# A change to a kernel

A Trainium2 kernel in Tile for eight cores. Each change is traced through the code before it is run; then its result is given, and at the end why.

## The inputs

From the reference program:

~~~python
D_MODEL = 1024
BATCH = 1
SEQ = 1024
DEPTH = 1
ML_H = 4
ML_HD = D_MODEL // 8
ML_W = ML_H * ML_HD
ML_CONV = 4
ML_CHUNK = 64
ATT_H = 8
ATT_KV = 2
ATT_HD = 64
ATT_W = ATT_H * ATT_HD
WINDOW = 128
ATT_BLOCK = WINDOW
ROPE_THETA = 10000.0
MIX_W = ML_W + ATT_W
IN_COLS = 4 * ML_W + 2 * ML_H + ATT_W + 2 * ATT_KV * ATT_HD
D_FF = 2816
FFN_CONV = 3
N_MOD = 6
RMS_EPS = 1e-6
kernel_name = "hybrid_mlstm_swa_convffn_layer"
_drawn_inputs = setup_float32
def setup_float32(seed: int = 0) -> dict:
    key = jax.random.key(0)
    ks = jax.random.split(key, 24)
    f32 = jnp.float32
    nrm = lambda k, shp, s: jax.random.normal(k, shp, f32) * s
    gain = lambda k, shp: 1.0 + 0.05 * jax.random.normal(k, shp, f32)
    L = DEPTH
    f_bias = jnp.linspace(3.0, 6.0, ML_H, dtype=f32)[None, :] + nrm(ks[7], (L, ML_H), 0.1)
    return {
        "x": nrm(ks[0], (BATCH, SEQ, D_MODEL), 1.0),
        "c": nrm(ks[1], (BATCH, D_MODEL), 1.0),
        "w_ada": nrm(ks[2], (L, D_MODEL, N_MOD * D_MODEL), 0.5 * D_MODEL ** -0.5),
        "b_ada": nrm(ks[3], (L, N_MOD * D_MODEL), 0.02),
        "pre_mix_g": gain(ks[4], (L, D_MODEL)),
        "w_in": nrm(ks[5], (L, D_MODEL, IN_COLS), D_MODEL ** -0.5),
        "ml_conv_w": nrm(ks[6], (L, ML_CONV, 2 * ML_W), ML_CONV ** -0.5),
        "ml_conv_b": nrm(ks[8], (L, 2 * ML_W), 0.02),
        "ml_i_b": nrm(ks[9], (L, ML_H), 0.1),
        "ml_f_b": f_bias,
        "ml_norm_g": gain(ks[10], (L, ML_H, ML_HD)),
        "attn_sinks": nrm(ks[11], (L, ATT_H), 1.0),
        "attn_norm_g": gain(ks[12], (L, ATT_W)),
        "w_out": nrm(ks[13], (L, MIX_W, D_MODEL), MIX_W ** -0.5),
        "post_mix_g": gain(ks[14], (L, D_MODEL)),
        "pre_ffn_g": gain(ks[15], (L, D_MODEL)),
        "w_up": nrm(ks[16], (L, D_MODEL, 2 * D_FF), D_MODEL ** -0.5),
        "ffn_conv_w": nrm(ks[17], (L, FFN_CONV, 2 * D_FF), FFN_CONV ** -0.5),
        "ffn_conv_b": nrm(ks[18], (L, 2 * D_FF), 0.02),
        "w_down": nrm(ks[19], (L, D_FF, D_MODEL), D_FF ** -0.5),
        "post_ffn_g": gain(ks[20], (L, D_MODEL)),
    }
def setup_float32(seed=0):
    import zlib
    import numpy as np
    out = dict(_drawn_inputs(seed))
    spreads = {}
    factors = {'pre_mix_g': 3.941,
     'ml_conv_b': 64.0,
     'ml_i_b': 200.0,
     'ml_norm_g': 7.908,
     'attn_sinks': 22.9,
     'attn_norm_g': 4.366,
     'post_mix_g': 4.058,
     'pre_ffn_g': 2.942,
     'ffn_conv_b': 7.449,
     'post_ffn_g': 4.208}
    for name, (base, spread) in spreads.items():
        noise = np.random.default_rng([zlib.crc32(name.encode()), seed]).standard_normal(out[name].shape)
        drawn = base * np.exp(spread * noise) if base else spread * noise
        out[name] = __import__('jax').numpy.asarray(drawn.astype(out[name].dtype))
    for name, factor in factors.items():
        out[name] = (out[name] * factor).astype(out[name].dtype)
    return out
def setup_inputs():
    return {k: jnp.asarray(v).astype(jnp.bfloat16) for k, v in setup_float32(0).items()}
~~~

## The kernel

This version passes the check below. Parts that the changes do not touch are left out, as marked.

~~~python
import math
import numpy as np
import ml_dtypes
import concourse.bass as bass
from concourse import mybir
from concourse.replica_groups import get_dma_mask_from_physical, logical_to_physical_core_id
BF = mybir.dt.bfloat16
F32 = mybir.dt.float32
I32 = mybir.dt.int32
ET = mybir.EngineType
OP = mybir.AluOpType
AF = mybir.ActivationFunctionType
AX = mybir.AxisListType
NEG = -1e30
EPS = 1e-6
LN_S = math.log(0.25 / math.sqrt(128.0))
def input_shard_spec():
    return {
        "w_down": (None, "hbm", None),
        "w_ada": (None, ("core_a", "core_b", "hbm"), None),
        "c": (None, ("core_a", "core_b", "hbm")),
    }
def _consts():
# ... lines 24 to 51 left out
    return kt.reshape(1024, 532), bfc.astype(ml_dtypes.bfloat16)
def _peer(arm, r):
    ph = logical_to_physical_core_id(arm.logical - arm.logical % 8 + r, 0)
    me = int(arm) % 128
    return dict(pid=ph % 8, routing_id=arm.pa.rid, dma_engine_mask=get_dma_mask_from_physical(me, ph))
def _from(arm, r):
    ph = logical_to_physical_core_id(arm.logical - arm.logical % 8 + r, 0)
    return bin(get_dma_mask_from_physical(ph, int(arm) % 128)).count("1")
def kernel(tc, ins, outs):
# ... lines 61 to 65 left out
    V, S, G, T = nc.vector, nc.scalar, nc.gpsimd, nc.tensor
    dep = mybir.DependencyInfo(mybir.DependencyClass.Sync, mybir.DependencyReason.DATA)
    def x2d(n):
        a = ins[n]
        return a.rearrange("o a b -> (o a) b")
    with tc.sbuf_pool(name="sb", bufs=1) as sb, tc.psum_pool(name="ps", bufs=1) as ps:
        def st(shape, dt, name, tag=None):
            return sb.tile(shape, dt, name=name, tag=tag or name)
        def pt(shape=(128, 512), dt=F32, tag="b", bufs=4, name="pb"):
            return ps.tile(list(shape), dt, name=name, tag=tag, bufs=bufs)
        def rsqrt(y, x, bias, scale=1.0):
            t = sb.tile([128, 4], F32, name="lt", tag="lt", bufs=2)[:, 0:x.shape[1]]
            S.activation(t, x, AF.Ln, bias=bias, scale=scale)
            S.activation(y, t, AF.Exp, scale=-0.5)
# ... lines 80 to 84 left out
        hxp = st([128, 8, 130], BF, "hxp")
        yr = st([128, 1024], BF, "yr")
        gath = st([128, 2, 7, 512], BF, "gath")
# ... lines 88 to 94 left out
        crow = st([128, 128], BF, "crow")
# ... lines 96 to 101 left out
        hxo = st([128, 8, 130], BF, "hxo")
# ... lines 103 to 107 left out
        V.memset(zr[:], 0.0)
# ... lines 109 to 111 left out
        for i in range(4):
            V.memset(Sx[i][:], 0.0)
        def ld(t, src, eng=None):
            return (eng or nc.sync).dma_start(out=t, in_=src)
        with tc.manual_schedule(engines={ET.PE, ET.Activation, ET.DVE, ET.Pool, ET.SP}), \
             tc.collective(replica_groups=[list(range(8))],
                           shared_outs=[mod1[:], mod2[:], stall[:], hxp[:], halo1[:], halo2[:], yr[:], gath[:]],
                           sems=9) as cx:
            s_m1, s_m2, s_st, s_h, s_halo, s_y, s_o0, s_o1, s_loc = cx.sems
            A_ = nc.scalar
# ... lines 122 to 157 left out
            def bulk(t, src):
                d = ld(t, src)
                if len(chain) >= 3:
                    tc.add_manual_dep(d.ins, chain[-3].ins.name, dep, reason="pace")
                chain.append(d)
            wi = {}
            def load_wi(nm, lo, n):
                t = st([128, 8, n], BF, "wi_" + nm)
                wi[nm] = t
                for i in range(n // 256):
                    bulk(t[:, :, i * 256:(i + 1) * 256], win[:, :, lo + i * 256:lo + (i + 1) * 256])
            def load_main():
                load_wi("v", 1024, 512)
                for d in chain:
                    tc.add_manual_dep(d.ins, m1mm.ins.name, dep, reason="pace")
                ld(kt[:, 0:148], d_kt[bass.ds(pid * 128, 128), 0:148])
                load_wi("k", 512, 512)
                ld(kt[:, 148:532], d_kt[bass.ds(pid * 128, 128), 148:532])
                load_wi("kv", 2568, 256)
                load_wi("a", 2056, 512)
                load_wi("q", 0, 512)
            def load_main2():
                n0 = len(chain)
                load_wi("o", 1536, 512)
                for m in smc:
                    tc.add_manual_dep(chain[n0].ins, m.ins.name, dep, reason="pace")
                for i in range(2):
                    bulk(wa2[:, i * 2048:(i + 1) * 2048], wada[:, 2048 + i * 2048:4096 + i * 2048])
                for i in (2, 3, 0, 1):
                    bulk(wo[:, 2 * i:2 * i + 2, :], wov[:, 2 * i:2 * i + 2, :])
# ... lines 188 to 192 left out
            def load_wu(j, tag):
                n = 256 if j < 5 else 128
                t = st([128, 8, 2, n], BF, f"wu{j}", tag)
                wu[j] = t
                for gv in range(2):
                    bulk(t[:, :, gv, :], wupv[:, :, bass.ds(cc_ * 1408 + gv * 2816 + j * 256, n)])
            wd = {}
            wdv = x2d("w_down").rearrange("(k p) n -> p k n", p=128)
            def load_wd(j, tag):
                n = 4 if j < 2 else 3
                t = st([128, 4, 1024], BF, f"wd{j}", tag)
                wd[j] = t
                for i in range(0, n, 2):
                    m = min(n, i + 2)
                    bulk(t[:, i:m, :], wdv[:, 4 * j + i:4 * j + m, :])
            pw = pt(tag="y")
            def fill(t, n):
                for _ in range(n):
                    T.matmul(t, warm[:, 0:128], warm[:], start=True, stop=True)
            def warmup(n):
                fill(pw[:], n)
            warmup(5)
# ... lines 215 to 222 left out
            for j in range(16):
                mm = T.matmul(pm[:, j:j + 1], wa1[:, j * 128:(j + 1) * 128], cact[:], start=True, stop=True)
                m1mm = m1mm or mm
# ... lines 226 to 233 left out
            ld(crC[16:24, :], rows("post_ffn_g"), G)
            cx.wait_inc(s_m1, inc, acquire=[mod1[:]])
            ssx = st([128, 2], F32, "ssx")
            rx = st([128, 2], F32, "rx")
# ... lines 238 to 251 left out
            warmup(2)
            pcc = pt(dt=BF, shape=(128, 1024), tag="y")
            T.transpose(pcc[:, 0:48], crow[0:48, :], ident[0:48, 0:48])
            ccol = st([128, 48], F32, "ccol")
            V.tensor_copy(ccol[:], pcc[:, 0:48])
            dq = st([128, 32, 128], BF, "dq", "S8")
            def build_dq(tiles, eng):
                for i in tiles:
                    for tap in range(4):
                        c_ = tap * 8 + i
                        if eng is G:
                            G.tensor_tensor(dq[:, c_, :], ident, ccol[:, c_:c_ + 1].to_broadcast([128, 128]), OP.mult)
                        else:
                            V.tensor_scalar_mul(dq[:, c_, :], ident, ccol[:, c_:c_ + 1])
            AB1 = st([128, 16], F32, "AB1")
# ... lines 267 to 270 left out
            def x_t(xs_):
                for k4 in range(2):
                    ph = pt(dt=BF, shape=(128, 1024))
                    for kk in range(4):
                        k = 4 * k4 + kk
                        T.transpose(ph[:, kk * 128:(kk + 1) * 128], xs_[:, k * 128:(k + 1) * 128], ident)
                    phs.append(ph)
            x_t(xso)
            hT = st([128, 8, 256], BF, "hT", "S4")
            def h_evac(own):
                for kk in range(4):
                    for k4 in range(2):
                        k = 4 * k4 + kk
                        dst = hT[:, k, own * 128:own * 128 + 128]
                        src = phs[(0 if own else 2) + k4][:, kk * 128:(kk + 1) * 128]
                        if k4 == 0:
                            V.tensor_scalar(dst, src, AB1[:, 8 + k:9 + k], AB1[:, k:k + 1], OP.mult, OP.add)
                        else:
                            S.activation(dst, src, AF.Identity, bias=AB1[:, k:k + 1], scale=AB1[:, 8 + k:9 + k])
# ... lines 290 to 317 left out
            wie = st([128, 8, 132], BF, "pre")
            def qk_proj(base, jps=(0, 1)):
                for jp in jps:
                    pu = pt(shape=(128, 2, 256))
                    for jj in range(2):
                        j = 2 * jp + jj
                        for k in range(8):
                            T.matmul(pu[:, jj, 0:131], wi["q" if base == 0 else "k"][:, k, j * 128:(j + 1) * 128], hT[:, k, 125:256], start=k == 0, stop=k == 7)
                    i = base + 2 * jp
                    (S.copy if jp else V.tensor_copy)(wie[:, i:i + 2, 0:131], pu[:, :, 0:131])
            def qk_conv(base, mm_only=False):
                pq_ = pt(shape=(128, 4, 128))
                for j in range(4):
                    i = base + j
                    T.matmul(pq_[:, j, :], crow[:], ident[:, 32 + i:33 + i].to_broadcast([128, 128]), start=True, stop=False)
                    for tap in range(4):
                        T.matmul(pq_[:, j, :], dq[:, tap * 8 + i, :], wie[:, i, tap:tap + 128], start=False, stop=tap == 3)
                if mm_only:
                    return pq_
                qk_silu(base, pq_)
            thq = []
            def qk_silu(base, pq_, both=True):
                th = sb.tile([128, 4, 128], F32, name="th", tag="rp1", bufs=1)
                S.activation(th[:], pq_[:], AF.Tanh, scale=0.5)
                if both:
                    V.scalar_tensor_tensor(qkT[:, base:base + 4, :], th[:], 1.0, pq_[:], OP.add, OP.mult)
                else:
                    thq.append(th)
            def gate_cols():
                pT_ = pt(tag="y")
                id4 = identf[0:4, 0:4]
                T.matmul(pT_[:, 12:16], Mr[:, 127:128].to_broadcast([4, 128]), id4, start=True, stop=True)
                T.matmul(pT_[:, 16:20], Fr[:, 127:128].to_broadcast([4, 128]), id4, start=True, stop=True)
                T.transpose(pT_[:, 0:4], ar[:], id4)
                T.transpose(pT_[:, 4:8], Mr[:], id4)
                T.transpose(pT_[:, 8:12], Fr[:], id4)
                return pT_
# ... lines 355 to 361 left out
            GC = st([128, 20], F32, "GC")
# ... lines 363 to 375 left out
            def kv_proj(i):
                for k in range(8):
                    T.matmul(pkv[:, i, :], hT[:, k, i * 128:(i + 1) * 128], wi["kv"][:, k, :], start=k == 0, stop=k == 7)
# ... lines 379 to 395 left out
            def load_frow():
                for tap in range(3):
                    for gv in range(2):
                        i = (tap * 2 + gv) * 11
                        ld(frow[i:i + 11, :], fcw[tap:tap + 1, bass.ds(ccg * 1408 + gv * 2816, 1408)].rearrange("o (k p) -> (o k) p", p=128), G)
                for gv in range(2):
                    i = 66 + gv * 11
                    ld(frow[i:i + 11, :], ins["ffn_conv_b"][:, bass.ds(ccg * 1408 + gv * 2816, 1408)].rearrange("o (k p) -> (o k) p", p=128), G)
# ... lines 404 to 410 left out
            for arm in tc.SwitchCoreId([ET.Pool], n=128):
                me = arm.logical % 8
                n = sum(_from(arm, r) for r in range(me))
                if n:
                    cx.wait_inc(s_st, n, acquire=[stall[:]])
            qr = st([128, 4, 2, 64], BF, "qr")
            kr = st([128, 2, 2, 64], BF, "kr")
            S.copy(va[:, :, :, 0:64], pkv[:, :, 128:256].rearrange("p t (h d) -> p t h d", h=2))
            t1 = sb.tile([128, 2, 2, 64], F32, name="rp1", tag="rp1", bufs=1)
            t2 = sb.tile([128, 2, 2, 64], F32, name="rp2", tag="rp2", bufs=1)
# ... lines 421 to 427 left out
            for g in range(2):
# ... lines 429 to 431 left out
                t1 = sb.tile([128, 4, 64], F32, name="rq1", tag=f"rq1{g}", bufs=1)
                t2 = sb.tile([128, 4, 64], F32, name="rq2", tag=f"rq2{g}", bufs=1)
# ... lines 434 to 446 left out
            def masks():
                for p in range(2):
                    for g in range(2):
                        pb = pt(shape=(128, 2, 256), tag="y")
                        psc[p, g] = pb
                        T.matmul(pb[:], ident, am[:].unsqueeze(1).to_broadcast([128, 2, 256]), start=True, stop=False)
            DT = st([128, 4, 128], BF, "DT")
# ... lines 454 to 489 left out
            def carry_i(j, eng):
                q_ = sb.tile([128, 4, 128], BF, name="qs", tag="qs", bufs=7)
                eng.tensor_tensor(q_[:], ident.unsqueeze(1).to_broadcast([128, 4, 128]), Ax[:, :, j:j + 1].to_broadcast([128, 4, 128]), OP.mult)
                qs[j] = q_
# ... lines 494 to 514 left out
            def soft(p):
                for g in range(2):
                    for ii in range(2):
                        i = 2 * p + ii
                        S.activation(pr[:, g, i, :], psc[p, g][:, ii, :], AF.Exp, bias=nm[:, g, i:i + 1], scale=0.125)
            def p_t(i, en, pp=None):
                pp = pp if pp is not None else pt(dt=BF, shape=(128, 1024), tag="y")
                for g in range(2):
                    for kb in range(2):
                        T.transpose(pp[:, (g * 2 + kb) * 128:(g * 2 + kb + 1) * 128], pr[:, g, i, kb * 128:(kb + 1) * 128], ident)
                (S.copy if en is S else V.tensor_copy)(pTs[:, i, :, :, :].rearrange("p g k t -> p (g k t)"), pp[:, 0:512])
# ... lines 526 to 538 left out
            def o_mm(ks):
                for k in ks:
                    T.matmul(po[:], hT[:, k, 128:256], wi["o"][:, k, :], start=k == 0, stop=k == 7)
# ... lines 542 to 554 left out
            minc = cx.remote_dma_broadcast_einops(mod2[:], m2p[:], remote_sem=s_m2, repeat="R p f -> S p R f")
            cx.wait_inc(s_m2, minc, acquire=[mod2[:]])
            poa = [pt(shape=(128, 4, 128), tag="y") for _ in range(2)]
            for g in range(2):
# ... lines 559 to 585 left out
            ssa = st([128, 1], F32, "ssa")
# ... lines 587 to 594 left out
            for i in range(2):
                (S.copy if i else V.tensor_copy)(cst[:, 2 * i:2 * i + 2, :], pCs[i][:, :, 0:129])
# ... lines 597 to 601 left out
            py = [pt(tag="y") for _ in range(2)]
# ... lines 603 to 606 left out
            AB2 = st([128, 32], F32, "AB2")
            def out_half(hf):
                for jp, en in ((0, V), (1, S)):
                    pth = pt(dt=BF, shape=(128, 1024))
                    for j in range(2):
                        k = hf * 4 + jp * 2 + j
                        T.transpose(pth[:, j * 128:(j + 1) * 128], hcat[:, k, :], ident)
                    for j in range(2):
                        k = hf * 4 + jp * 2 + j
                        if jp == 0:
                            V.tensor_scalar_mul(hcT[:, k, :], pth[:, j * 128:(j + 1) * 128], ccol[:, 40 + k:41 + k])
                        else:
                            S.mul(hcT[:, k, :], pth[:, j * 128:(j + 1) * 128], ccol[:, 40 + k:41 + k])
            def out_mm(hf):
                for j in range(4):
                    k = hf * 4 + j
                    for nb in range(2):
                        T.matmul(py[nb][:], hcT[:, k, :], wo[:, k, nb * 512:(nb + 1) * 512], start=k == 4, stop=k == 3)
# ... lines 625 to 648 left out
            T.transpose(pc2[0:32, 0:128], AB2[:], identf)
            m2b = st([32, 128], BF, "m2b")
            S.copy(m2b[:], pc2[0:32, 0:128])
            def gain_rows(gi, base, tag, cp):
                gb = st([128, 1024], BF, f"G{gi}")
                for nb in range(2):
                    pgb = pt(tag=tag)
                    for j in range(4):
                        r = base + nb * 4 + j
                        T.matmul(pgb[:, j * 128:(j + 1) * 128], ident[0:32, r:r + 1].to_broadcast([32, 128]), m2b[:], start=True, stop=True)
                    cps.append((cp, gb[:, nb * 512:(nb + 1) * 512], pgb[:]))
                G12.append(gb)
            G12 = []
            cps = []
            gain_rows(0, 0, "b", S.copy)
            gain_rows(1, 24, "y", V.tensor_copy)
            for cp, o_, i_ in cps[0:2]:
                cp(o_, i_)
# ... lines 667 to 671 left out
            for cp, o_, i_ in cps[2:4]:
                cp(o_, i_)
            for nb in range(2):
                for k in range(4):
                    T.matmul(py[nb][:], hcT[:, k, :], wo[:, k, nb * 512:(nb + 1) * 512], start=False, stop=k == 3)
            ssy = st([128, 2], F32, "ssy")
            sst = st([128, 2], F32, "sst")
            sxt = st([128, 2], F32, "sxt")
# ... lines 680 to 682 left out
            by = st([128, 1], F32, "by")
            ry, r1, ryr = (st([128, 1], F32, n) for n in ("ry", "r1", "ryr"))
            for nb in range(2):
                S.activation(junk[:, hs_[nb]], py[nb][:], AF.Square, accum_out=ssy[:, nb:nb + 1])
                V.tensor_tensor(tt[:, hs_[nb]], py[nb][:], G12[0][:, hs_[nb]], OP.mult)
                if nb == 1:
                    rsqrt(ry[:], ssy[:, 1:2], by[:], 1.0 / 1024)
                V.scalar_tensor_tensor(junk3[:, hs_[nb]], tt[:, hs_[nb]], 2.0 / 1024, xo[:, hs_[nb]], OP.mult, OP.mult, accum_out=sxt[:, nb:nb + 1])
                S.activation(junk[:, hs_[nb]], tt[:, hs_[nb]], AF.Square, scale=1.0 / 32, accum_out=sst[:, nb:nb + 1])
                if nb == 0:
                    V.tensor_scalar(by[:], ssy[:, 0:1], 1.0 / 1024, EPS, OP.mult, OP.add)
            ss1 = st([128, 4], F32, "ss1")
            V.tensor_tensor(ss1[:, 0:1], sxt[:, 0:1], sxt[:, 1:2], OP.add)
            V.tensor_tensor(ss1[:, 1:2], sst[:, 0:1], sst[:, 1:2], OP.add)
            V.scalar_tensor_tensor(ss1[:, 2:3], ss1[:, 1:2], ry[:], ss1[:, 0:1], OP.mult, OP.add)
            rsqrt(r1[:], ss1[:, 2:3], bx1[:], ry[:])
            S.preload_act_table_set("gelu_apprx_tanh_and_others")
            dg1 = st([128, 2, 128], BF, "dg1")
            V.tensor_scalar_mul(dg1[:, 0, :], ident, r1[:])
            V.tensor_tensor(ryr[:], ry[:], r1[:], OP.mult)
            V.tensor_scalar_mul(dg1[:, 1, :], ident, ryr[:])
            xr = st([128, 512], BF, "xr")
            V.tensor_scalar_mul(xr[:], xo[:, hs_[1]], r1[:])
            V.scalar_tensor_tensor(xr[:], tt[:, hs_[1]], ryr[:], xr[:], OP.mult, OP.add)
            hlast = st([128, 8, 2], BF, "hlast")
            pf = pt()
            fill(pf[:], 18)
            def h2_evac(k, src, en):
                if en is S:
                    S.activation(hxo[:, k, 2:130], src, AF.Identity, bias=AB2[:, 8 + k:9 + k], scale=AB2[:, 16 + k:17 + k])
                else:
                    V.tensor_scalar(hxo[:, k, 2:130], src, AB2[:, 16 + k:17 + k], AB2[:, 8 + k:9 + k], OP.mult, OP.add)
            for k4 in range(2):
# ... lines 716 to 721 left out
                for kk in range(2):
                    h2_evac(k4 * 2 + kk, ph[:, kk * 128:(kk + 1) * 128], S if k4 else V)
            for k4 in range(2, 4):
                ph = pt(dt=BF, shape=(128, 1024))
                if k4 == 2:
                    fill(ph[:].bitcast(F32), 2)
                for kk in range(2):
                    o_ = (k4 - 2) * 256 + kk * 128
                    T.transpose(ph[:, kk * 128:(kk + 1) * 128], xr[:, o_:o_ + 128], ident)
                for kk in range(2):
                    h2_evac(k4 * 2 + kk, ph[:, kk * 128:(kk + 1) * 128], S if k4 == 3 else V)
            hl = V.tensor_copy(hlast[:], hxo[:, :, 128:130])
            def load_late():
                n0 = len(chain)
                load_wu(4, "wi_a")
                load_wd(2, "wi_q")
                load_wu(5, "wi_kv")
                for d in chain[n0:n0 + 3]:
                    tc.add_manual_dep(d.ins, hl.ins.name, dep, reason="pace")
            load_late()
            for arm in tc.SwitchCoreId([ET.Pool], n=128):
# ... lines 743 to 751 left out
                if me % 2 == 1 and me > 1:
                    n += _from(arm, me - 2)
                cx.wait_inc(s_h, _from(arm, me ^ 1), acquire=[hxp[:]])
                if n:
                    cx.wait_inc(s_halo, n, acquire=[halo1[:], halo2[:]])
            for arm in tc.SwitchCoreId([ET.Pool], n=128):
                me = arm.logical % 8
                nl = sum(_from(arm, r) for r in range(me + 1, 8))
                if nl:
                    cx.wait_inc(s_loc, nl, acquire_for_writing=[stm[:]], block_collective=True)
            aT = st([128, 2, 11, 128], BF, "aT", "wi_o")
            aTo, aTp = aT[:, 0], aT[:, 1]
            yq = [pt(tag="y") for _ in range(4)]
            def up(ct, own, early=False):
                hx = hxo if own else hxp
                lo = 2 if early else 0
                pu = [pt() for _ in range(2)]
                for gv in range(2):
                    for k in range(8):
                        T.matmul(pu[gv][:, lo:130], wu[ct // 2][:, k, gv, (ct % 2) * 128:(ct % 2) * 128 + 128], hx[:, k, lo:130], start=k == 0, stop=k == 7)
                return pu
            def up_halo(ct, pu):
                for gv in range(2):
                    for k in range(8):
                        T.matmul(pu[gv][:, 0:2], wu[ct // 2][:, k, gv, (ct % 2) * 128:(ct % 2) * 128 + 128], hxo[:, k, 0:2], start=k == 0, stop=k == 7)
            def act0(ct, pu):
                res = []
                for gv in range(2):
                    t0 = sb.tile([128, 128], F32, name="f0", tag="f0", bufs=4)
                    i = (4 + gv) * 11 + ct
                    S.activation(t0[:], pu[gv][:, 2:130], AF.Identity, bias=fcol[:, 66 + gv * 11 + ct:67 + gv * 11 + ct], scale=fcol[:, i:i + 1])
                    res.append(t0)
                return res
            def act(ct, own, pu, t0s=None):
                t0s = t0s or act0(ct, pu)
                f = lambda tap, gv: fcol[:, (tap * 2 + gv) * 11 + ct:(tap * 2 + gv) * 11 + ct + 1]
                t1s, res = [], []
                for gv in range(2):
                    t1 = sb.tile([128, 128], F32, name="f1", tag="f1", bufs=4)
                    V.scalar_tensor_tensor(t1[:], pu[gv][:, 1:129], f(1, gv), t0s[gv][:], OP.mult, OP.add)
                    t1s.append(t1)
                for gv in range(2):
                    t2 = sb.tile([128, 128], BF, name="f2", tag="f2", bufs=4)
                    V.scalar_tensor_tensor(t2[:], pu[gv][:, 0:128], f(0, gv), t1s[gv][:], OP.mult, OP.add)
                    res.append(t2)
                gg = sb.tile([128, 128], BF, name="gg", tag="gg", bufs=3)
                S.activation(gg[:], res[0][:], AF.Gelu_apprx_tanh)
                G.tensor_tensor((aTo if own else aTp)[:, ct, :], gg[:], res[1][:], OP.mult)
            def down(ct, own):
                a = aTo if own else aTp
                for nb in range(2):
                    T.matmul(yq[(0 if own else 2) + nb][:], a[:, ct, :], wd[ct // 4][:, ct % 4, nb * 512:(nb + 1) * 512],
                             start=ct == 0, stop=ct == 10 and not own)
            early = []
            for ct in range(2):
                pu = up(ct, True, True)
                early.append((ct, pu, act0(ct, pu)))
            V.tensor_copy(hxo[:, :, 0:2], halo1[:])
            V.scalar_tensor_tensor(hxp[:, :, 0:2], hlast[:], pc[:, 1:2], halo2[:], OP.mult, OP.add)
            for ct, pu, t0s in early:
                up_halo(ct, pu)
                act(ct, True, pu, t0s)
            x1 = st([128, 1024], BF, "x1", "S2d")
            order = [(0, False), (1, False)]
            for ct in range(2, 6):
                order += [(ct, False), (ct, True)]
            order += [(ct, False) for ct in range(6, 11)] + [(ct, True) for ct in range(6, 11)]
            pend = [(0, True), (1, True)]
            for ct, own in order:
                pu = up(ct, own)
                act(ct, own, pu)
                down(*pend.pop(0))
                pend.append((ct, own))
                if (ct, own) in ((4, True), (5, True)):
                    x1t = sb.tile([128, 512], F32, name="x1t", tag="rp1", bufs=1)
                    S.mul(x1t[:], tt[:, hs_[ct - 4]], ry[:])
                    G.tensor_tensor(x1[:, hs_[ct - 4]], x1t[:], xo[:, hs_[ct - 4]], OP.add)
                if (ct, own) == (7, True):
# ... lines 830 to 832 left out
                    for arm in tc.SwitchCoreId([ET.Pool], n=128):
                        me = arm.logical % 8
                        cx.remote_dma(yr[:], yp[:], remote_sem=s_y, **_peer(arm, me ^ 1))
                        cx.wait_inc(s_y, _from(arm, me ^ 1), acquire=[yr[:]])
            for nb in range(2):
                T.matmul(yq[nb][:], ident, yr[:, nb * 512:(nb + 1) * 512], start=False, stop=False)
            (c0, _), (c1, _) = pend
            for nb in range(2):
                for ct in (c0, c1):
                    T.matmul(yq[nb][:], aTo[:, ct, :], wd[ct // 4][:, ct % 4, nb * 512:(nb + 1) * 512], start=False, stop=ct == c1)
            S.preload_act_table_set("natural_log_exp_and_others")
# ... lines 844 to 847 left out
            for nb in range(2):
                S.activation(junk[:, hs_[nb]], yq[nb][:], AF.Square, accum_out=ssf[:, nb:nb + 1])
                V.tensor_tensor(tf[:, hs_[nb]], yq[nb][:], G12[1][:, hs_[nb]], OP.mult)
                if nb == 0:
                    V.tensor_scalar(bf_[:], ssf[:, 0:1], 1.0 / 1024, EPS, OP.mult, OP.add)
            rsqrt(rf[:], ssf[:, 1:2], bf_[:], 1.0 / 1024)
            ob = st([128, 1024], BF, "ob", "S2a")
            of = out.rearrange("o a b -> (o a) b")
            for nb in range(2):
                V.scalar_tensor_tensor(ob[:, hs_[nb]], tf[:, hs_[nb]], rf[:], x1[:, hs_[nb]], OP.mult, OP.add)
            for arm in tc.SwitchCoreId([ET.Pool], n=128):
                me = arm.logical % 8
                for nb, s_ in ((0, s_o0), (1, s_o1)):
                    if me:
                        cx.remote_dma(gath[:, nb, me - 1, :], ob[:, hs_[nb]], remote_sem=s_, **_peer(arm, 0))
                    else:
                        cx.wait_inc(s_, sum(_from(arm, r) for r in range(1, 8)), acquire=[gath[:, nb, :, :]])
            with tc.If(pid == 0):
                nc.sync.dma_start(out=of[0:128, :], in_=ob[:])
                for nb in range(2):
                    nc.sync.dma_start(out=of[128:1024, nb * 512:(nb + 1) * 512].rearrange("(r p) n -> p r n", p=128), in_=gath[:, nb, :, :])
~~~

## The check

Each version is built for the chip and then run in the instruction-level simulator with its race detector on. The run must end, and the outputs must be finite and agree with the reference within bounds. A version can fail by a data race, a semaphore race, a deadlock, NaN or inf, wrong values, a read of memory that it has not written, or a refusal by the build. The simulator fills memory that was never written with NaN and refuses most reads of bytes that still belong to an earlier tile. Tile gives a tile its slot at its first write; tiles of one tag take their slots in the order in which the code first writes them, while other ready work may be reordered; a deadlock over slots is found when the kernel is built. The race detector takes semaphore waits and drains, with what follows from them, as order. Queue order serves between TensorE's matmuls and transposes, except in the row-tile case below; on another engine it does not order a compute instruction's write after an earlier compute instruction's read, whatever the distance. It also counts as data races, when nothing orders them, two engines on one PSUM bank and 32-partition quadrant, reads included; two matmuls from different row tiles of one tiling mode into one bank and quadrant; and two Pool instructions in which different Q7 cores both read or both write the same 16 partitions, the cores being counted from each operand's start partition. A wait on an engine's compute instruction covers its earlier compute instructions. Most reads of SBUF or PSUM bytes last written under another tensor's name are refused, padding included.

## Change 1, to the kernel above

~~~diff
--- before.py
+++ after.py
@@ -84,7 +84,7 @@
         halo2 = st([128, 8, 2], BF, "halo2")
         hxp = st([128, 8, 130], BF, "hxp")
         yr = st([128, 1024], BF, "yr")
-        gath = st([128, 2, 7, 512], BF, "gath")
+        gath = st([128, 4, 7, 256], BF, "gath")
         warm = st([128, 512], BF, "warm")
         stf = stall[:].rearrange("p a b -> p (a b)").bitcast(F32)
         V.memset(halo1[:], 0.0)
@@ -116,8 +116,8 @@
         with tc.manual_schedule(engines={ET.PE, ET.Activation, ET.DVE, ET.Pool, ET.SP}), \
              tc.collective(replica_groups=[list(range(8))],
                            shared_outs=[mod1[:], mod2[:], stall[:], hxp[:], halo1[:], halo2[:], yr[:], gath[:]],
-                           sems=9) as cx:
-            s_m1, s_m2, s_st, s_h, s_halo, s_y, s_o0, s_o1, s_loc = cx.sems
+                           sems=11) as cx:
+            s_m1, s_m2, s_st, s_h, s_halo, s_y, s_loc, *s_o = cx.sems
             A_ = nc.scalar
             cvec = st([128, 1], BF, "cvec")
             ld(cvec[:], ins["c"].rearrange("o k -> k o"))
@@ -222,7 +222,7 @@
             m1mm = None
             for j in range(16):
                 mm = T.matmul(pm[:, j:j + 1], wa1[:, j * 128:(j + 1) * 128], cact[:], start=True, stop=True)
-                m1mm = m1mm or mm
+                m1mm = mm
             m1p = st([128, 16], F32, "m1p")
             V.tensor_copy(m1p[:], pm[:, 0:16])
             inc = cx.remote_dma_broadcast_einops(mod1[:], m1p[:], remote_sem=s_m1, repeat="R p f -> S p R f")
@@ -249,11 +249,6 @@
             rsqrt(rx[:, 0:1], ssx[:, 0:1], epsc[:], 1.0 / 1024)
             bx1 = st([128, 1], F32, "bx1")
             V.tensor_scalar(bx1[:], ssx[:, 1:2], 1.0 / 1024, EPS, OP.mult, OP.add)
-            warmup(2)
-            pcc = pt(dt=BF, shape=(128, 1024), tag="y")
-            T.transpose(pcc[:, 0:48], crow[0:48, :], ident[0:48, 0:48])
-            ccol = st([128, 48], F32, "ccol")
-            V.tensor_copy(ccol[:], pcc[:, 0:48])
             dq = st([128, 32, 128], BF, "dq", "S8")
             def build_dq(tiles, eng):
                 for i in tiles:
@@ -263,6 +258,7 @@
                             G.tensor_tensor(dq[:, c_, :], ident, ccol[:, c_:c_ + 1].to_broadcast([128, 128]), OP.mult)
                         else:
                             V.tensor_scalar_mul(dq[:, c_, :], ident, ccol[:, c_:c_ + 1])
+            warmup(2)
             AB1 = st([128, 16], F32, "AB1")
             V.tensor_reduce(AB1[:], mod1[:].rearrange("p r f -> p f r"), AX.X, OP.add)
             V.tensor_tensor(AB1[:], AB1[:], cA[:, 8:24], OP.add)
@@ -276,6 +272,10 @@
                         T.transpose(ph[:, kk * 128:(kk + 1) * 128], xs_[:, k * 128:(k + 1) * 128], ident)
                     phs.append(ph)
             x_t(xso)
+            pcc = pt(dt=BF, shape=(128, 1024), tag="y")
+            T.transpose(pcc[:, 0:48], crow[0:48, :], ident[0:48, 0:48])
+            ccol = st([128, 48], F32, "ccol")
+            V.tensor_copy(ccol[:], pcc[:, 0:48])
             hT = st([128, 8, 256], BF, "hT", "S4")
             def h_evac(own):
                 for kk in range(4):
@@ -583,6 +583,8 @@
                     h = 2 * i + hh
                     T.matmul(pN[:, hh, 0:129], sD[:, h, :], vaug[:, h, :], start=True, stop=True)
                 pNs.append(pN)
+            for i in range(2):
+                (S.copy if i else V.tensor_copy)(cst[:, 2 * i:2 * i + 2, :], pCs[i][:, :, 0:129])
             ssa = st([128, 1], F32, "ssa")
             S.activation(junk[:, 0:512], oat[:].rearrange("p g i d -> p (g i d)"), AF.Square, accum_out=ssa[:])
             ra = st([128, 1], F32, "ra")
@@ -592,14 +594,13 @@
                 S.mul(nloc[:, h, :], pNs[h // 2][:, h % 2, 0:129], E12[:, 0, h:h + 1])
             hcat = st([128, 8, 128], BF, "hcat", "S2a")
             V.tensor_scalar_mul(hcat[:, 4:8, :].rearrange("p a b -> p (a b)"), oat[:].rearrange("p g i d -> p (g i d)"), ra[:])
-            for i in range(2):
-                (S.copy if i else V.tensor_copy)(cst[:, 2 * i:2 * i + 2, :], pCs[i][:, :, 0:129])
             pI = [pt(shape=(128, 2, 256)) for _ in range(2)]
             for h in range(4):
                 T.matmul(pI[h // 2][:, h % 2, 0:129], qkT[:, h, :], cst[:, h, :], start=True, stop=True)
             V.tensor_scalar(sg[:], sg[:], 1.0, 0.5, OP.add, OP.mult)
             hcT = st([128, 8, 128], BF, "hcT", "S2c")
-            py = [pt(tag="y") for _ in range(2)]
+            py = [pt(tag="y", shape=(128, 256)) for _ in range(4)]
+            qs_ = [slice(256 * q, 256 * q + 256) for q in range(4)]
             pcC = pt(dt=BF, shape=(128, 1024))
             T.transpose(pcC[:, 0:24], crC[:], ident[0:24, 0:24])
             cC = st([128, 24], F32, "cC")
@@ -618,10 +619,9 @@
                         else:
                             S.mul(hcT[:, k, :], pth[:, j * 128:(j + 1) * 128], ccol[:, 40 + k:41 + k])
             def out_mm(hf):
-                for j in range(4):
-                    k = hf * 4 + j
-                    for nb in range(2):
-                        T.matmul(py[nb][:], hcT[:, k, :], wo[:, k, nb * 512:(nb + 1) * 512], start=k == 4, stop=k == 3)
+                kq = [(hf * 4 + j, q) for j in range(4) for q in range(4)]
+                for k, q in kq if hf else sorted(kq, key=lambda t: t[1]):
+                    T.matmul(py[q][:], hcT[:, k, :], wo[:, k, qs_[q]], start=k == 4, stop=k == 3)
             out_half(1)
             num = st([128, 4, 129], F32, "num")
             ssm = st([128, 4], F32, "ssm")
@@ -646,73 +646,75 @@
                 V.scalar_tensor_tensor(hcat[:, h, :], num[:, h, 0:128], rm[:, h:h + 1], sg[:, h, :], OP.mult, OP.mult)
             out_mm(1)
             pc2 = pt()
+            fill(pc2[:], 2)
             T.transpose(pc2[0:32, 0:128], AB2[:], identf)
             m2b = st([32, 128], BF, "m2b")
             S.copy(m2b[:], pc2[0:32, 0:128])
-            def gain_rows(gi, base, tag, cp):
+            def gain_rows(gi, base, pgb=None, nf=0):
                 gb = st([128, 1024], BF, f"G{gi}")
                 for nb in range(2):
-                    pgb = pt(tag=tag)
+                    p_ = pgb or pt()
+                    if nb == 0 and nf:
+                        fill(p_[:], nf)
                     for j in range(4):
                         r = base + nb * 4 + j
-                        T.matmul(pgb[:, j * 128:(j + 1) * 128], ident[0:32, r:r + 1].to_broadcast([32, 128]), m2b[:], start=True, stop=True)
-                    cps.append((cp, gb[:, nb * 512:(nb + 1) * 512], pgb[:]))
+                        T.matmul(p_[:, j * 128:(j + 1) * 128], ident[0:32, r:r + 1].to_broadcast([32, 128]), m2b[:], start=True, stop=True)
+                    S.copy(gb[:, nb * 512:(nb + 1) * 512], p_[:])
                 G12.append(gb)
             G12 = []
-            cps = []
-            gain_rows(0, 0, "b", S.copy)
-            gain_rows(1, 24, "y", V.tensor_copy)
-            for cp, o_, i_ in cps[0:2]:
-                cp(o_, i_)
+            gain_rows(0, 0, nf=2)
             pfr = pt(dt=BF, shape=(128, 1024))
             T.transpose(pfr[:, 0:88], frow[:], ident[0:88, 0:88])
             fcol = st([128, 88], F32, "fcol")
             S.copy(fcol[:], pfr[:, 0:88])
             out_half(0)
-            for cp, o_, i_ in cps[2:4]:
-                cp(o_, i_)
-            for nb in range(2):
-                for k in range(4):
-                    T.matmul(py[nb][:], hcT[:, k, :], wo[:, k, nb * 512:(nb + 1) * 512], start=False, stop=k == 3)
-            ssy = st([128, 2], F32, "ssy")
-            sst = st([128, 2], F32, "sst")
-            sxt = st([128, 2], F32, "sxt")
+            out_mm(0)
+            ssy, sst, sxt = (st([128, 4], F32, n) for n in ("ssy", "sst", "sxt"))
             tt = st([128, 1024], BF, "tt", "S4b")
             hs_ = [slice(0, 512), slice(512, 1024)]
             junk3 = st([128, 1024], BF, "junk3", "rp1")
-            by = st([128, 1], F32, "by")
             ry, r1, ryr = (st([128, 1], F32, n) for n in ("ry", "r1", "ryr"))
-            for nb in range(2):
-                S.activation(junk[:, hs_[nb]], py[nb][:], AF.Square, accum_out=ssy[:, nb:nb + 1])
-                V.tensor_tensor(tt[:, hs_[nb]], py[nb][:], G12[0][:, hs_[nb]], OP.mult)
-                if nb == 1:
-                    rsqrt(ry[:], ssy[:, 1:2], by[:], 1.0 / 1024)
-                V.scalar_tensor_tensor(junk3[:, hs_[nb]], tt[:, hs_[nb]], 2.0 / 1024, xo[:, hs_[nb]], OP.mult, OP.mult, accum_out=sxt[:, nb:nb + 1])
-                S.activation(junk[:, hs_[nb]], tt[:, hs_[nb]], AF.Square, scale=1.0 / 32, accum_out=sst[:, nb:nb + 1])
-                if nb == 0:
-                    V.tensor_scalar(by[:], ssy[:, 0:1], 1.0 / 1024, EPS, OP.mult, OP.add)
             ss1 = st([128, 4], F32, "ss1")
-            V.tensor_tensor(ss1[:, 0:1], sxt[:, 0:1], sxt[:, 1:2], OP.add)
-            V.tensor_tensor(ss1[:, 1:2], sst[:, 0:1], sst[:, 1:2], OP.add)
-            V.scalar_tensor_tensor(ss1[:, 2:3], ss1[:, 1:2], ry[:], ss1[:, 0:1], OP.mult, OP.add)
-            rsqrt(r1[:], ss1[:, 2:3], bx1[:], ry[:])
-            S.preload_act_table_set("gelu_apprx_tanh_and_others")
+            def y_sq(q):
+                S.activation(junk[:, qs_[q]], py[q][:], AF.Square, accum_out=ssy[:, q:q + 1])
+            def t_sq(q):
+                S.activation(junk[:, qs_[q]], tt[:, qs_[q]], AF.Square, scale=1.0 / 32, accum_out=sst[:, q:q + 1])
+            def t_xt(q):
+                V.tensor_tensor(tt[:, qs_[q]], py[q][:], G12[0][:, qs_[q]], OP.mult)
+                V.scalar_tensor_tensor(junk3[:, qs_[q]], tt[:, qs_[q]], 2.0 / 1024, xo[:, qs_[q]], OP.mult, OP.mult, accum_out=sxt[:, q:q + 1])
+            y_sq(0)
+            t_xt(0)
+            y_sq(1)
+            t_xt(1)
+            t_sq(0)
+            y_sq(2)
+            t_xt(2)
+            V.tensor_reduce(ss1[:, 0:1], ssy[:, 0:3], AX.X, OP.add)
+            t_sq(1)
+            y_sq(3)
+            V.tensor_scalar(ss1[:, 0:1], ss1[:, 0:1], 1.0 / 1024, EPS, OP.mult, OP.add)
+            t_xt(3)
+            rsqrt(ry[:], ssy[:, 3:4], ss1[:, 0:1], 1.0 / 1024)
+            t_sq(2)
+            t_sq(3)
+            V.tensor_reduce(ss1[:, 1:2], sxt[:], AX.X, OP.add)
+            V.tensor_reduce(ss1[:, 2:3], sst[:, 0:3], AX.X, OP.add)
+            V.scalar_tensor_tensor(ss1[:, 1:2], ss1[:, 2:3], ry[:], ss1[:, 1:2], OP.mult, OP.add)
+            V.scalar_tensor_tensor(ss1[:, 3:4], sst[:, 3:4], ry[:], ss1[:, 1:2], OP.mult, OP.add)
+            rsqrt(r1[:], ss1[:, 3:4], bx1[:], ry[:])
             dg1 = st([128, 2, 128], BF, "dg1")
-            V.tensor_scalar_mul(dg1[:, 0, :], ident, r1[:])
             V.tensor_tensor(ryr[:], ry[:], r1[:], OP.mult)
             V.tensor_scalar_mul(dg1[:, 1, :], ident, ryr[:])
-            xr = st([128, 512], BF, "xr")
-            V.tensor_scalar_mul(xr[:], xo[:, hs_[1]], r1[:])
-            V.scalar_tensor_tensor(xr[:], tt[:, hs_[1]], ryr[:], xr[:], OP.mult, OP.add)
+            S.mul(dg1[:, 0, :], ident, r1[:])
             hlast = st([128, 8, 2], BF, "hlast")
             pf = pt()
-            fill(pf[:], 18)
+            fill(pf[:], 8)
             def h2_evac(k, src, en):
                 if en is S:
                     S.activation(hxo[:, k, 2:130], src, AF.Identity, bias=AB2[:, 8 + k:9 + k], scale=AB2[:, 16 + k:17 + k])
                 else:
                     V.tensor_scalar(hxo[:, k, 2:130], src, AB2[:, 16 + k:17 + k], AB2[:, 8 + k:9 + k], OP.mult, OP.add)
-            for k4 in range(2):
+            for k4 in range(4):
                 ph = pt()
                 for kk in range(2):
                     k = k4 * 2 + kk
@@ -720,17 +722,9 @@
                     T.matmul(ph[:, kk * 128:(kk + 1) * 128], xo[:, ks], dg1[:, 0, :], start=True, stop=False)
                     T.matmul(ph[:, kk * 128:(kk + 1) * 128], tt[:, ks], dg1[:, 1, :], start=False, stop=True)
                 for kk in range(2):
-                    h2_evac(k4 * 2 + kk, ph[:, kk * 128:(kk + 1) * 128], S if k4 else V)
-            for k4 in range(2, 4):
-                ph = pt(dt=BF, shape=(128, 1024))
-                if k4 == 2:
-                    fill(ph[:].bitcast(F32), 2)
-                for kk in range(2):
-                    o_ = (k4 - 2) * 256 + kk * 128
-                    T.transpose(ph[:, kk * 128:(kk + 1) * 128], xr[:, o_:o_ + 128], ident)
-                for kk in range(2):
-                    h2_evac(k4 * 2 + kk, ph[:, kk * 128:(kk + 1) * 128], S if k4 == 3 else V)
+                    h2_evac(k4 * 2 + kk, ph[:, kk * 128:(kk + 1) * 128], S if k4 % 2 else V)
             hl = V.tensor_copy(hlast[:], hxo[:, :, 128:130])
+            S.preload_act_table_set("gelu_apprx_tanh_and_others")
             def load_late():
                 n0 = len(chain)
                 load_wu(4, "wi_a")
@@ -762,71 +756,75 @@
             aT = st([128, 2, 11, 128], BF, "aT", "wi_o")
             aTo, aTp = aT[:, 0], aT[:, 1]
             yq = [pt(tag="y") for _ in range(4)]
-            def up(ct, own, early=False):
-                hx = hxo if own else hxp
-                lo = 2 if early else 0
-                pu = [pt() for _ in range(2)]
+            def up_mm(ct, hx, pu, lo, hi):
                 for gv in range(2):
                     for k in range(8):
-                        T.matmul(pu[gv][:, lo:130], wu[ct // 2][:, k, gv, (ct % 2) * 128:(ct % 2) * 128 + 128], hx[:, k, lo:130], start=k == 0, stop=k == 7)
-                return pu
-            def up_halo(ct, pu):
-                for gv in range(2):
-                    for k in range(8):
-                        T.matmul(pu[gv][:, 0:2], wu[ct // 2][:, k, gv, (ct % 2) * 128:(ct % 2) * 128 + 128], hxo[:, k, 0:2], start=k == 0, stop=k == 7)
+                        T.matmul(pu[:, gv, lo:hi], wu[ct // 2][:, k, gv, (ct % 2) * 128:(ct % 2) * 128 + 128], hx[:, k, lo:hi], start=k == 0, stop=k == 7)
             def act0(ct, pu):
                 res = []
                 for gv in range(2):
-                    t0 = sb.tile([128, 128], F32, name="f0", tag="f0", bufs=4)
+                    t0 = sb.tile([128, 128], F32, name="f0", tag="f0", bufs=6)
                     i = (4 + gv) * 11 + ct
-                    S.activation(t0[:], pu[gv][:, 2:130], AF.Identity, bias=fcol[:, 66 + gv * 11 + ct:67 + gv * 11 + ct], scale=fcol[:, i:i + 1])
+                    S.activation(t0[:], pu[:, gv, 2:130], AF.Identity, bias=fcol[:, 66 + gv * 11 + ct:67 + gv * 11 + ct], scale=fcol[:, i:i + 1])
                     res.append(t0)
                 return res
-            def act(ct, own, pu, t0s=None):
-                t0s = t0s or act0(ct, pu)
+            def conv(ct, pu, t0s):
                 f = lambda tap, gv: fcol[:, (tap * 2 + gv) * 11 + ct:(tap * 2 + gv) * 11 + ct + 1]
                 t1s, res = [], []
                 for gv in range(2):
                     t1 = sb.tile([128, 128], F32, name="f1", tag="f1", bufs=4)
-                    V.scalar_tensor_tensor(t1[:], pu[gv][:, 1:129], f(1, gv), t0s[gv][:], OP.mult, OP.add)
+                    V.scalar_tensor_tensor(t1[:], pu[:, gv, 1:129], f(1, gv), t0s[gv][:], OP.mult, OP.add)
                     t1s.append(t1)
                 for gv in range(2):
-                    t2 = sb.tile([128, 128], BF, name="f2", tag="f2", bufs=4)
-                    V.scalar_tensor_tensor(t2[:], pu[gv][:, 0:128], f(0, gv), t1s[gv][:], OP.mult, OP.add)
+                    t2 = sb.tile([128, 128], BF, name="f2", tag="f2", bufs=6)
+                    V.scalar_tensor_tensor(t2[:], pu[:, gv, 0:128], f(0, gv), t1s[gv][:], OP.mult, OP.add)
                     res.append(t2)
+                return res
+            def gate(ct, own, res, en=G):
                 gg = sb.tile([128, 128], BF, name="gg", tag="gg", bufs=3)
                 S.activation(gg[:], res[0][:], AF.Gelu_apprx_tanh)
-                G.tensor_tensor((aTo if own else aTp)[:, ct, :], gg[:], res[1][:], OP.mult)
-            def down(ct, own):
+                en.tensor_tensor((aTo if own else aTp)[:, ct, :], gg[:], res[1][:], OP.mult)
+            def down(ct, own, nbs=(0, 1), stop=None):
                 a = aTo if own else aTp
-                for nb in range(2):
+                for nb in nbs:
                     T.matmul(yq[(0 if own else 2) + nb][:], a[:, ct, :], wd[ct // 4][:, ct % 4, nb * 512:(nb + 1) * 512],
-                             start=ct == 0, stop=ct == 10 and not own)
+                             start=ct == 0, stop=ct == 10 and not own if stop is None else stop)
+            NE = 3
             early = []
-            for ct in range(2):
-                pu = up(ct, True, True)
+            for ct in range(NE):
+                pu = pt(shape=(128, 2, 256))
+                up_mm(ct, hxo, pu, 2, 130)
                 early.append((ct, pu, act0(ct, pu)))
+            gain_rows(1, 24, pt())
             V.tensor_copy(hxo[:, :, 0:2], halo1[:])
             V.scalar_tensor_tensor(hxp[:, :, 0:2], hlast[:], pc[:, 1:2], halo2[:], OP.mult, OP.add)
+            wait = None
             for ct, pu, t0s in early:
-                up_halo(ct, pu)
-                act(ct, True, pu, t0s)
+                up_mm(ct, hxo, pu, 0, 2)
+                r_ = conv(ct, pu, t0s)
+                if wait:
+                    gate(*wait)
+                wait = (ct, True, r_)
             x1 = st([128, 1024], BF, "x1", "S2d")
-            order = [(0, False), (1, False)]
-            for ct in range(2, 6):
+            order = [(ct, False) for ct in range(NE)]
+            for ct in range(NE, 6):
                 order += [(ct, False), (ct, True)]
             order += [(ct, False) for ct in range(6, 11)] + [(ct, True) for ct in range(6, 11)]
-            pend = [(0, True), (1, True)]
+            pend = [(ct, True) for ct in range(NE)]
             for ct, own in order:
-                pu = up(ct, own)
-                act(ct, own, pu)
+                pu = pt(shape=(128, 2, 256))
+                up_mm(ct, hxo if own else hxp, pu, 0, 130)
+                t0s = act0(ct, pu)
+                r_ = conv(ct, pu, t0s)
+                gate(*wait)
+                wait = (ct, own, r_)
                 down(*pend.pop(0))
                 pend.append((ct, own))
                 if (ct, own) in ((4, True), (5, True)):
                     x1t = sb.tile([128, 512], F32, name="x1t", tag="rp1", bufs=1)
                     S.mul(x1t[:], tt[:, hs_[ct - 4]], ry[:])
                     G.tensor_tensor(x1[:, hs_[ct - 4]], x1t[:], xo[:, hs_[ct - 4]], OP.add)
-                if (ct, own) == (7, True):
+                if (ct, own) == (8, True):
                     yp = st([128, 1024], BF, "yp", "S2c")
                     V.tensor_copy(yp[:, 0:512], yq[2][:])
                     S.copy(yp[:, 512:1024], yq[3][:])
@@ -834,35 +832,36 @@
                         me = arm.logical % 8
                         cx.remote_dma(yr[:], yp[:], remote_sem=s_y, **_peer(arm, me ^ 1))
                         cx.wait_inc(s_y, _from(arm, me ^ 1), acquire=[yr[:]])
+            gate(*wait, en=V)
+            for ct, own in pend[:-1]:
+                down(ct, own)
             for nb in range(2):
                 T.matmul(yq[nb][:], ident, yr[:, nb * 512:(nb + 1) * 512], start=False, stop=False)
-            (c0, _), (c1, _) = pend
-            for nb in range(2):
-                for ct in (c0, c1):
-                    T.matmul(yq[nb][:], aTo[:, ct, :], wd[ct // 4][:, ct % 4, nb * 512:(nb + 1) * 512], start=False, stop=ct == c1)
-            S.preload_act_table_set("natural_log_exp_and_others")
+            down(*pend[-1], stop=True)
             ssf = st([128, 2], F32, "ssf")
             tf = st([128, 1024], F32, "tf", "S4b")
             bf_ = st([128, 1], F32, "bf_")
             rf = st([128, 1], F32, "rf")
             for nb in range(2):
                 S.activation(junk[:, hs_[nb]], yq[nb][:], AF.Square, accum_out=ssf[:, nb:nb + 1])
+                if nb:
+                    V.tensor_scalar(rf[:], ssf[:, 1:2], 1.0 / 1024, bf_[:], OP.mult, OP.add)
+                    G.tensor_scalar(rf[:], rf[:], -0.5, None, OP.pow)
+                else:
+                    V.tensor_scalar(bf_[:], ssf[:, 0:1], 1.0 / 1024, EPS, OP.mult, OP.add)
                 V.tensor_tensor(tf[:, hs_[nb]], yq[nb][:], G12[1][:, hs_[nb]], OP.mult)
-                if nb == 0:
-                    V.tensor_scalar(bf_[:], ssf[:, 0:1], 1.0 / 1024, EPS, OP.mult, OP.add)
-            rsqrt(rf[:], ssf[:, 1:2], bf_[:], 1.0 / 1024)
             ob = st([128, 1024], BF, "ob", "S2a")
             of = out.rearrange("o a b -> (o a) b")
-            for nb in range(2):
-                V.scalar_tensor_tensor(ob[:, hs_[nb]], tf[:, hs_[nb]], rf[:], x1[:, hs_[nb]], OP.mult, OP.add)
+            for q in range(4):
+                V.scalar_tensor_tensor(ob[:, qs_[q]], tf[:, qs_[q]], rf[:], x1[:, qs_[q]], OP.mult, OP.add)
             for arm in tc.SwitchCoreId([ET.Pool], n=128):
                 me = arm.logical % 8
-                for nb, s_ in ((0, s_o0), (1, s_o1)):
+                for q, s_ in enumerate(s_o):
                     if me:
-                        cx.remote_dma(gath[:, nb, me - 1, :], ob[:, hs_[nb]], remote_sem=s_, **_peer(arm, 0))
+                        cx.remote_dma(gath[:, q, me - 1, :], ob[:, qs_[q]], remote_sem=s_, **_peer(arm, 0))
                     else:
-                        cx.wait_inc(s_, sum(_from(arm, r) for r in range(1, 8)), acquire=[gath[:, nb, :, :]])
+                        cx.wait_inc(s_, sum(_from(arm, r) for r in range(1, 8)), acquire=[gath[:, q, :, :]])
             with tc.If(pid == 0):
                 nc.sync.dma_start(out=of[0:128, :], in_=ob[:])
-                for nb in range(2):
-                    nc.sync.dma_start(out=of[128:1024, nb * 512:(nb + 1) * 512].rearrange("(r p) n -> p r n", p=128), in_=gath[:, nb, :, :])
+                for q in range(4):
+                    nc.sync.dma_start(out=of[128:1024, qs_[q]].rearrange("(r p) n -> p r n", p=128), in_=gath[:, q, :, :])
~~~

### Trace

1. The hunks in order.
   - `gath` becomes [128,4,7,256]. `sems` goes 9 to 11, with a new unpacking order.
   - `m1mm` becomes the last of 16 matmuls instead of the first.
   - The `pcc`/`ccol` block moves after `x_t(xso)`; `warmup(2)` stays ahead of `AB1`.
   - The `cst` copies move up, ahead of `ssa`.
   - `py` becomes four [128,256] tiles of tag "y"; `out_mm` is reordered.
   - `gain_rows` copies at once on ScalarE; gain 1 moves after the early up-projections.
   - The norm works in quarters (`ssy`, `sst`, `sxt`, `ss1`); `by` and `xr` go; h2 uses matmuls for all eight k.
   - The gelu table preload moves later.
   - `pu` is one (128,2,256) tile; `f0` and `f2` go to bufs=6; `gate` is delayed; `NE = 3`.
   - The tail uses `G.tensor_scalar` with `OP.pow`, and four output quarters over `s_o`.

2. Semaphores and gather. 11 sems minus seven named leaves four in `s_o`, one per q. `gath` keeps 2*7*512 = 4*7*256 = 7168 elements per partition. Sender me=1 writes `gath[:, q, 0, :]` and me=7 writes `[:, q, 6, :]`, each 256 wide, matching `ob[:, qs_[q]]`. Core 0 waits per q for `_from` summed over r = 1..7, exactly the senders of that q. No semaphore carries two quarters, and each `acquire` names the slice its quarter fills. The output copy reads [128,7,256] into 896 rows by 256 columns. Consistent.

3. Does `m1mm = mm` create a cycle? Loads in `chain` now wait on matmul 15 instead of 0. `load_main` adds the dependency to everything in `chain` at that time, so had `wa1` been in `chain`, its load would already have waited on matmul 0, which reads it. The matmuls read `wa1` and `cact`, loaded earlier in program order. No new edge runs from matmul 15 back to the paced loads in the printed lines.

4. `pcc`/`ccol`. Between the old and new place, `build_dq` is only defined; its `ccol` name is looked up at call time. `x_t` uses two tag "b" tiles, `pcc` one of tag "y", so the slots do not cross. Three unprinted lines near `AB1` are mostly visible in the hunk. Nothing there reads `ccol`.

5. `cst`. Are `pCs` complete at the new place? The hunk's numbering leaves three unseen lines between `ra` and `S.mul(nloc...)`: room for the `rsqrt`, the `nloc` tile and the `for`. `cst` and `pCs` originate in left-out lines; nothing printed between the two places writes either. The readers `pI` still follow.

6. `py` slots. Tag "y" has four bufs, each one bank. The old code held two `py` and two gain-1 tiles at once right after `out_mm(1)`, and the only tile between was `pc2` (tag "b"). So every older "y" tile had its readers before this point and all four slots can drain. Gain 1 no longer takes "y". The four `py` are released by `y_sq` and `t_xt` before `yq` is first written. No slot cycle.

7. `out_mm` accumulation. hf=1: k=4..7, each with q=0..3, start at k=4 only. hf=0: sorted by q, so q=0 takes k=0..3, stop at k=3, no start. Each q has its own bank, so one start never clears another's written-bits. All eight k contribute.

8. Fills. `fill(p_, 2)` writes with K=128, then K=32 matmuls with start=True overwrite all four 128-column pieces. Both row ranges begin at row 0 and the modes differ, so they are not different row tiles of one mode; queue order holds. `fill(pc2)` is followed by a K=128 transpose. With a given `pgb`, the nb=1 matmuls overwrite a bank that `S.copy` read, and Tile orders that.

9. Norm algebra. `ss1[0]` = (ssy0+ssy1+ssy2)/1024+EPS, and Ln adds ssy3/1024: full mean. Then `ss1[1]` = sxt sum, then + ry*(sst0..2); `ss1[3]` adds ry*sst3; r1 = rsqrt(ry*ss1[3]+bx1). This equals the old formula. `t_sq(q)` follows `t_xt(q)` everywhere; the reduce of `sst[:, 0:3]` follows `t_sq(2)`. All columns are written before being read.

10. Do ScalarE and VectorE collide on `py[q]`? `y_sq` and `t_xt` read one bank with no data link. The Trainium skill says reads by two engines in one bank and quadrant collide. Tile's bank tracker serializes same-bank pairs of two engines within a tensor, reads too, so this closes.

11. One-bank `pu`. (128,2,256) fp32 is 2 KiB. gv=0 finishes k=7 before gv=1 starts; a start clears bits over the bank, not data, by the PSUM page of the Trainium skill. The halo pass writes columns 0:2 of each gv with its own start and leaves 2:130 intact. `act0` reading gv=1 beside `conv` reading gv=0 is again one tensor's bank, serialized as in step 10.

12. "b" slots: pu0, pu1, pu2 and the gain-1 tile fill four. The first loop `pu` takes whichever of them is released first; the readers of all four stand earlier in order. `f0`: three early trips write six tiles into six slots. `f2`: at most conv(n), conv(n+1) before gate(n), four tiles of six. No deadlock.

13. Pipeline. `order` has 3+6+10 = 19 entries. Early: gates 0 and 1 done, wait=(2,True). Trip 0: gate(2T), down(0T). Trip 3, (3F): gate(2F), down(0F), starting `yq[2:4]`. Trip 16, (8T): gate(7T), down of entry 13 = (10F), then `yp` copies `yq[2]`, `yq[3]`: complete, with stop set. After the loop pend = 8T, 9T, 10T; `gate(10T)` runs on VectorE, 8T and 9T accumulate, `yr` is added, 10T stops. Each of 11 own tiles is counted once, each gated before its down.

14. Does Pool block? `cx.wait_inc(s_y)` stands before gates 8T and 9T on Pool, but each core sends `yp` first and `yp` needs only gates through 10F. No mutual wait.

15. h2. `dg1` halves are written by S (r1) and V (ryr), both read by matmul; k=4..7 now use the same xo and tt products as k=0..3. `xr` has no reader left. `early` ct=2 needs `wu[1]`, which `load_late` does not load; the old code used it for ct=2 too, so its load stands earlier, in left-out lines.

16. Tail. `rf` = ssf1/1024 + bf_, then pow -0.5 on Pool, in place, in SBUF (Pool touches no PSUM). The Trainium skill does not say whether Pool accepts pow; the operands are otherwise legal and the base is positive. Square needs no Ln/Exp set, so the dropped preload leaves no missing table. `tf` reuses "S4b" after `tt`'s last read at (5T).

17. Space: +1024 (`f0`) +512 (`f2`) -1024 (`xr`), about 0.5 KiB; the total cannot be formed.

18. Nothing traced fails. The riskiest new access is the halo write and cross-engine reading in a shared `pu` bank, closed by finished groups plus bank-level ordering. Residual doubts are Pool's pow and space. Forecast: it passes.

Verdict before the run: it passes the check (chance of passing: 82 in 100).

### Result

The version was refused by the build.

~~~text
AssertionError: tensor_scalar on nc.gpsimd: op0=pow and op1=bypass must each be one of bypass, add, subtract, mult, max, min, is_equal, is_gt, is_ge, is_le, is_lt, the Pool engine's TENSOR_SCALAR op set (neuron-cc: NCC_IXCG966 "Instruction engine check failed (Pool)"; a bit-vector op pair is a Vector-engine-only form there, NCC_IBIR766). not_equal and the bit-vector ops run on nc.vector.tensor_scalar; divide, pow, mod and abs_max on neither engine's tensor_scalar
~~~

## Trying a fix

The assertion says that op0=pow is outside the set that `tensor_scalar` on Pool accepts, and that pow runs on neither Pool's nor VectorE's `tensor_scalar`. The change brought the op in with `G.tensor_scalar(rf[:], rf[:], -0.5, None, OP.pow)` in the tail; its op1=bypass is allowed. Step 16 only raised Pool's pow as a doubt. No other printed line uses `OP.pow`. The repair has to supply (mean square + EPS) to the power -0.5 in `rf`. Moving the op to VectorE would be refused too. The helper `rsqrt` does it on ScalarE: Ln of `ssf[:, 1:2]` / 1024 + `bf_`, then Exp with scale -0.5, which also takes in the preceding VectorE add. As Gelu ran before it, the table preload that the change dropped returns with it.

~~~diff
--- before.py
+++ after.py
@@ -839,4 +839,5 @@
                 T.matmul(yq[nb][:], ident, yr[:, nb * 512:(nb + 1) * 512], start=False, stop=False)
             down(*pend[-1], stop=True)
+            S.preload_act_table_set("natural_log_exp_and_others")
             ssf = st([128, 2], F32, "ssf")
             tf = st([128, 1024], F32, "tf", "S4b")
@@ -846,6 +847,5 @@
                 S.activation(junk[:, hs_[nb]], yq[nb][:], AF.Square, accum_out=ssf[:, nb:nb + 1])
                 if nb:
-                    V.tensor_scalar(rf[:], ssf[:, 1:2], 1.0 / 1024, bf_[:], OP.mult, OP.add)
-                    G.tensor_scalar(rf[:], rf[:], -0.5, None, OP.pow)
+                    rsqrt(rf[:], ssf[:, 1:2], bf_[:], 1.0 / 1024)
                 else:
                     V.tensor_scalar(bf_[:], ssf[:, 0:1], 1.0 / 1024, EPS, OP.mult, OP.add)
~~~

No pow is left. `bf_` is written at nb=0, before `rsqrt` reads it at nb=1, and the helper already gives `ry` and `r1` in this version. Its `lt` tile has two slots of its own tag, so the patch adds no space. The preload stands after the last Gelu. What the refusal may have hidden is the total of SBUF, about 0.5 KiB above the old one, and any race in the shared `pu` banks; both look sound. Chance of passing: 83 in 100.

The patched version passed the check.

The run confirms that the patched version builds and agrees with the reference; it was not run on a chip. The patch cures the fault: the program no longer holds the refused operation, and no order is added. It gives up one part of the change, the tail's inverse root on Pool without a switch of activation tables. The returned preload had no run of its own, so its need is not proven.

## Why change 1 failed

The rule that decides the case comes from the builder's message: `tensor_scalar` on Pool has its own set of ALU operations, and an operation outside that set is refused when the instruction is created. Shapes, slots and semaphores play no part. Before the change these lines were protected because the tail took its inverse root through the `rsqrt` helper, two ScalarE activations without any ALU power.

On a chip. The build refuses this version, so no program exists and nothing reaches a chip.

The trace in hindsight. Step 16 went wrong. It named the operation and left its acceptance by Pool open, then closed on "the operands are otherwise legal and the base is positive". Placement in SBUF and the sign of the base do not answer whether the instruction has the operation. Step 18 carried the point as a residual doubt and still forecast a pass. The printed code gave a warning: every other ALU operation printed on `G` is a mult or an add through `G.tensor_tensor`, so `G.tensor_scalar` and `OP.pow` were both new there.

Step 14 treated `cx.wait_inc(s_y, ...)` as a Pool wait ahead of gates 8T and 9T. It holds no engine: later accesses to `yr` wait for the count. The absence of mutual waiting stands.

Two small miscounts did no harm. Step 4 spoke of three unprinted lines near `AB1`; lines 267 to 270 are four, and the hunk shows two of them, so its claim that nothing there reads `ccol` was not seen for the other two. Step 6 called `pc2` the only tile between `out_mm(1)` and the gain-1 tiles; the old `gain_rows(0, 0, "b", S.copy)` stood there too with two PSUM tiles, but of tag "b", so the count of "y" slots is unchanged.

To carry over. When a change introduces an ALU operation on an engine and instruction that the passing code does not use, check that exact triple, here pow in Pool's tensor_scalar. If no source confirms it, count it as a leading risk of refusal.
